# A change to a kernel

A Trainium2 kernel in raw Bass. Each change is traced through the code before it is run; then its result is given, and at the end why.

## The inputs

From the reference program:

~~~python
D_MODEL = 1024
BATCH = 1
SEQ = 256
DEPTH = 2
CONV_WIDTH = D_MODEL
CONV_K = 3
POOL_WIDTH = D_MODEL
POOL_GROUPS = 4
POOL_WINDOWS = (2, 4, 8, 16)
N_HEADS = 16
N_KV_HEADS = 4
HEAD_DIM = D_MODEL // N_HEADS
WINDOW = 128
BLOCK = 128
N_BUCKETS = 32
MAX_DISTANCE = 128
N_BRANCHES = 3
D_FF = -(-8 * D_MODEL // (3 * 256)) * 256
EPS = 1e-6
NEG_INF = -1e30
Q_WIDTH = N_HEADS * HEAD_DIM
KV_WIDTH = N_KV_HEADS * HEAD_DIM
IN_SIZES = (CONV_WIDTH, CONV_WIDTH, CONV_WIDTH, POOL_WIDTH, Q_WIDTH, KV_WIDTH, KV_WIDTH,
            D_MODEL, D_MODEL, D_MODEL)
IN_TOTAL = sum(IN_SIZES)
DEPTH_2 = 1
HG_HEADS = 4
HG_HD = 128
HG_WIDTH = HG_HEADS * HG_HD
HG_CHUNK = 64
NSA_HEADS = 8
NSA_KV_HEADS = 2
NSA_HD = 64
NSA_GROUP = NSA_HEADS // NSA_KV_HEADS
NSA_WIDTH = NSA_HEADS * NSA_HD
NSA_KV_WIDTH = NSA_KV_HEADS * NSA_HD
N_BRANCH = 3
CMP_BLOCK = 32
CMP_STRIDE = 16
CMP_HIDDEN = 256
SLC_BLOCK = 64
SLC_TOPK = 16
SLC_Q_CHUNK = 64
WIN = 512
WIN_Q_BLOCK = 128
ROPE_DIM = NSA_HD // 4
def setup_inputs(seed=0):
    out = dict(first_inputs(seed))
    for name, value in second_inputs(seed + 1).items():
        if name != "x":
            out[name + "_2"] = value
    return out
def setup_inputs(seed=0):
    import zlib
    import numpy as np
    out = dict(_drawn_inputs(seed))
    spreads = {}
    factors = {'pool_scale': 4.122,
     'attn_sink': 27.697,
     'g_ffn': 2.9,
     'g_final': 2.683,
     'norm1_g_2': 6.708,
     'hg_norm_g_2': 21.408,
     'q_norm_g_2': 91.269,
     'k_norm_g_2': 29.9,
     'pe_cmp_2': 200.0,
     'norm2_g_2': 19.899,
     'conv_b_2': 20.029}
    for name, (base, spread) in spreads.items():
        noise = np.random.default_rng([zlib.crc32(name.encode()), seed]).standard_normal(out[name].shape)
        drawn = base * np.exp(spread * noise) if base else spread * noise
        out[name] = __import__('jax').numpy.asarray(drawn.astype(out[name].dtype))
    for name, factor in factors.items():
        out[name] = (out[name] * factor).astype(out[name].dtype)
    return out
~~~

## The kernel

This version passes the check below. Parts that the changes do not touch are left out, as marked.

~~~python
from contextlib import ExitStack
import math
import numpy as np
import concourse.bass as bass
from concourse import mybir
F32 = mybir.dt.float32
F32R = mybir.dt.float32r
I32 = mybir.dt.int32
ALU = mybir.AluOpType
ACT = mybir.ActivationFunctionType
AX = mybir.AxisListType
P = 128
T = 256
NT = T // P
D = 1024
KT = D // P
L = 2
H1, KV1, HD = 16, 4, 64
PAIRS1 = H1 // 2
UNITS1 = PAIRS1 * NT
# ... lines 21 to 26 stand in the diff
EPS = 1e-6
NEG = -1e30
CHUNK = 2048
RING = 4
F_MIN = 2.0 ** -63
ROUND = 1.5 * 2.0 ** 23
TWO_PI = (6.28125, float(np.float32(1.934051513671875e-3)), 2 * math.pi - 6.28125 - 1.934051513671875e-3)
PI_LOW = 3.1415925
HG = 4
H2 = 8
NCMP = (T - 32) // 16 + 1
UNITS2 = 3 * (H2 // 2)
LEVELS = [1, 2, 4, 8, 16, 32, 64]
PADW = 16
PW = T + 2 * PADW
LAYER_JOBS = (
    [("v", 0), ("k", 0)] + [("q", j) for j in range(4)] + [("kd", 0), ("kd", 1)]
    + [(n, j) for j in range(4) for n in ("c", "x", "b")]
    + [(n, j) for j in range(4) for n in ("ga", "wa")]
# ... lines 46 to 52 left out
JOB = {job: k for k, job in enumerate(LAYER_JOBS)}
ACT_JOBS = [x for x in LAYER_JOBS if x[0] in ("k", "v", "c", "u", "ga", "gp", "gt")]
DVE_JOBS = [x for x in LAYER_JOBS if x[0] in ("q", "kd", "x", "b", "wa", "wp", "wt", "gate", "up")]
ATT_STEPS = UNITS1 + 3
ATT_EARLY = [JOB["c", 0] + i for i in (2, 3, 5, 6, 8, 9, 11)] + [JOB["ga", 0] + i for i in range(7)]
ATT_LAYER = ([{k: i for i, k in enumerate(ATT_EARLY + [JOB["gp", j] for j in range(4)] + [JOB["wp", 3]])}]
             + [{k: i for i, k in enumerate([JOB["c", 0]] + ATT_EARLY + [JOB["gp", j] for j in range(4)])}] * (L - 1))
# ... lines 60 to 62 left out
ADA_AT = {k: a for a, k in enumerate([JOB["gt", j] for j in range(4)] + list(range(JOB["gate", 1], NJOBS)))}
assert len(ADA_AT) == ADA_L
GATES = [("ga", j) for j in range(4)] + [("gp", j) for j in range(4)] + [("gt", j) for j in range(4)] \
    + [("gate", j) for j in range(FJ)]
def ffn_order(first, second):
    out = []
    for j in range(FJ):
        out += [(first, j), (second, j)]
        if 0 < j < FJ - HELD:
            out.append(("down", j - 1))
    return out + [("down", j) for j in range(FJ - 1 - HELD, FJ)]
def layer_stream(l):
    ffn = ffn_order("gate", "up")[1:]
    cut = ffn.index(("down", 4)) + 1
    ahead = (l + 1, "v", 0) if l + 1 < L else (L, "nq", 0)
    second = [] if l + 1 < L else [(L, "nq", 1)]
    later = ffn.index(("down", 5)) + 1
    return [(l, *c) for c in (
        [("v", 0)] * (l == 0) + [("k", 0)] + [("q", j) for j in range(4)]
        + [(n, j) for j in range(4) for n in ("c", "x", "b")]
        + [(n, j) for j in range(4) for n in ("ga", "wa")]
# ... lines 84 to 88 left out
STREAM = [x for l in range(L) for x in layer_stream(l)] + [(L, *c) for c in (
# ... lines 90 to 93 left out
    + ffn_order("fa", "fv"))]
# ... lines 95 to 98 left out
AHEAD = [(l, "gate", 0) for l in range(L)] + [(l, "v", 0) for l in range(1, L)] + [(L, "nq", 0), (L, "nq", 1), (L, "out", 3), (L, "fa", 0)]
# ... lines 100 to 104 left out
BLOCK2_JOBS = (
# ... lines 106 to 108 left out
    + [(n, j) for j in range(FJ) for n in ("fa", "fv")]
# ... lines 110 to 112 left out
HG_STEPS = 2 + len(LEVELS)
NQ, NK = H2, 6
# ... lines 115 to 129 left out
def kernel_body(nc, x_in, stream, ada, params, consts, masks, positions, rel_bias,
                      onehot, inv_count, sink, bias_rows, rows_in, c_in, norm_rows, out):
    with ExitStack() as ctx:
        def sb(name, shape, dt=F32):
            return ctx.enter_context(nc.sbuf_tensor(name, shape, dt))
        def sem(name):
            return ctx.enter_context(nc.semaphore(name))
# ... lines 137 to 156 left out
        sinks = sb("sinks", [P, L * H1])
        invc = sb("invc", [P, 4 * 16])
        rel_bias_sb = sb("rel_bias_sb", [33, H1])
# ... lines 160 to 170 left out
        q_first = nc.alloc_sbuf_tensor_at("q_first", [P, H1 // 2, T], F32R, offset=arena_at + 4 * Q_FIRST)
        q_last = nc.alloc_sbuf_tensor_at("q_last", [P, H1 // 2, T], F32R, offset=arena_at + 4 * Q_LAST)
# ... lines 173 to 191 left out
        bias_t = one(H1, 3 * P)
        ao_first = one(PAIRS1 // 2, T)
        ao_last = one(H1 // 2, T)
# ... lines 195 to 211 left out
        def q_heads(j, odd):
            a = 4 * j % (H1 // 2) + odd
            return (q_first if j < 2 else q_last), slice(HD * odd, HD * (odd + 1)), \
                slice(HD * (1 - odd), HD * (2 - odd)), slice(a, a + 3, 2)
# ... lines 216 to 266 left out
        fy = arena[:, 8 * HG * T:8 * HG * T + 6 * T].rearrange("p (a b c) -> p a b c", a=3, b=2)
# ... lines 268 to 274 left out
        beside = {"gate": feed.rearrange("p a k t -> p a (k t)"),
                  "v": v_beside[:, :, :], "nq": nq_beside[:, :, :],
                  "out": nq_beside[:, :, :], "fa": fa_beside[:, :, :]}
# ... lines 278 to 285 left out
        bias_dram = nc.dram_tensor("bias_by_distance", (H1 * SHIFTS * (SKEW + 1),), F32, kind="Internal").ap()
# ... lines 287 to 293 left out
        def stat(u, row, groups):
            return st[:, u % 2, 4 * row:4 * row + groups]
# ... lines 296 to 301 left out
            at, w = PARAMS[name]
            return prm[:, at + a:at + (w if n is None else a + n)]
        def cc(name, a=0, n=None):
            at, w = CONSTS[name]
            return cst[:, at + a:at + (w if n is None else a + n)]
        ident = cc("ident")
        def layer_params(l):
            return prmc("layer", 48 * l, 8), prmc("layer", 48 * l + 8, 8), prmc("layer", 48 * l + 16, 8), \
                prmc("layer", 48 * l + 24, 24)
        w_loaded = [sem(f"w_loaded{i}") for i in range(RING)]
        small_loaded = sem("small_loaded")
        tables_in = sem("tables_in")
        bias_loaded = sem("bias_loaded")
        x_loaded = [sem("x_loaded0"), sem("x_loaded1")]
        block2_loaded = sem("block2_loaded")
        first_loaded = sem("first_loaded")
        first_tables = sem("first_tables")
        ada_loaded = [sem("ada_loaded0"), sem("ada_loaded1")]
# ... lines 320 to 326 stand in the diff
        mod_ready = sem("mod_ready")
        mod_out = sem("mod_out")
        x_ready = sem("x_ready")
        sq_ready = sem("sq_ready")
        var_ready = sem("var_ready")
        xs_ready = sem("xs_ready")
        x_turned = sem("x_turned")
        std_ready = sem("std_ready")
        h_ready = sem("h_ready")
        tile_done = sem("tile_done")
        tile_turned = sem("tile_turned")
        tile_high = sem("tile_high")
        tile_ready = sem("tile_ready")
        tok_ready = sem("tok_ready")
        tok_turned = sem("tok_turned")
        gain_in = sem("gain_in")
        xg_ready = sem("xg_ready")
        x_scaled = sem("x_scaled")
# ... lines 345 to 351 left out
        job_done = sem("job_done")
# ... lines 353 to 365 left out
        down_used = sem("down_used")
# ... lines 367 to 440 left out
        fa_read = sem("fa_read")
# ... lines 442 to 444 left out
        fsig = sem("fsig")
# ... lines 446 to 455 left out
        def release2(job):
            n, j = job
            if n in ("fa", "fv"):
                return fa_read, 2 * j + (n == "fv") + 1
            return act_evac, L * len(ACT_JOBS) + EVACUATED.index(job) + 1
        def chunk_read(x):
            l, n, j = x
            if n == "down":
                return down_used, l * FJ + j + 1
            k = (JOB["wp", 3] if n == "wp" else JOB[n, j]) if l < L else BJ[n, j]
            return job_done, l * NJOBS + k + 1
        def loaded(x):
            return w_loaded[AT[x] % RING], (AT[x] // RING + 1) * 16
        row_bank = [[JOB["wt", 2 * n + i] % 4 for i in range(NT)] for n in range(2)]
        def x_quarter(q):
            return x[:, q[0], q[1] * 2 * T:(q[1] + 1) * 2 * T]
        def reader_of_gate(i, l):
            n, j = GATES[i]
            if n == "ga":
# ... lines 475 to 480 left out
        FFN_BANK = {"gate": 2, "up": 0, "fa": 0, "fv": 2}
# ... lines 482 to 507 left out
                for s in range(RING):
                    src = stream[it * RING + s]
                    sp.wait_ge(wl_ready, it * (2 * RING) + 2 * (s + 1 - RING))
                    sp.dma_start(ring[:, s, :], src).then_inc(w_loaded[s], 16)
            for g in range(looped, NCHUNKS):
                sp.wait_ge(wl_ready, 2 * (g - RING + 1))
                if STREAM[g - RING] in UNSPLIT:
                    sp.wait_ge(cmp_used, UNSPLIT.index(STREAM[g - RING]) // 2 + 1)
                sp.dma_start(ring[:, g % RING, :], stream[g]).then_inc(w_loaded[g % RING], 16)
            for i, q in enumerate(QUARTERS["rows"]):
                sp.wait_ge(out_ready, i + 1)
                sp.dma_start(out[q[0] * P:(q[0] + 1) * P, q[1] * 2 * T:(q[1] + 1) * 2 * T], x_quarter(q)) \
                    .then_inc(out_done, 16)
            sp.wait_ge(out_done, 64)
        @block.gpsimd
        def _(pool):
            pool.wait_ge(bias_sb, 1)
            by_distance = S1.rearrange("p u h s -> p (u h s)")[0:H1, 0:SKEW]
# ... lines 526 to 537 stand in the diff
                pool.dma_start(dst, src).then_inc(block2_loaded, 16)
            pool.wait_ge(c_sig, 2)
            pool.dma_start(gain[:, :], norm_rows[0].partition_broadcast(P)).then_inc(gain_in, 16)
            row_at = {10: 1, ADA_L + 2: 2, ADA_L + 10: 3}
            for a in range(NADA):
                if a in row_at:
                    i = row_at[a]
                    pool.wait_ge(xs_ready, 4 * i + 4)
                    pool.dma_start(gain[:, :], norm_rows[i].partition_broadcast(P)).then_inc(gain_in, 16)
                if a % ADA_L == 0:
                    pool.wait_ge(s_done, (a // ADA_L + 1) * UNITS1)
                if a >= 2:
                    pool.wait_ge(ada_summed, a - 1)
                pool.dma_start(ada_ring[:, a % 2, :], ada[a]).then_inc(ada_loaded[a % 2], 16)
            pool.wait_ge(x_ready, 8 * L + 4)
            for a in (SC, hid4, V4, kcmp):
                pool.memset(a, 0.0).then_inc(zeroed, 1)
            pool.wait_ge(job_done, L * NJOBS + BJ["nq", 1] + 1)
# ... lines 556 to 567 left out
        def _(pe):
# ... lines 569 to 591 left out
            def product(out_, a, b, first, last):
                pe.matmul(out_, a[0], b[0], start=first, stop=False)
                pe.matmul(out_, a[0], b[1], start=False, stop=False)
                return pe.matmul(out_, a[1], b[0], start=False, stop=last)
            def project(b, c, rhs, ready={}, at=0, kts=KT, parts=(0, 1)):
                w = [chunk(c, T, part) for part in range(2)]
                to, cols = ([a(m) for m in range(2)] for a in (lambda m: bank[b][:, m * T:(m + 1) * T],
                                                               lambda m: slice(m * P, (m + 1) * P)))
# ... lines 600 to 641 left out
            def tile_lows(b, c, at, last):
                w = chunk(c, T, 1)
                for m in range(2):
                    for k in range(KT):
                        if m == 0 and k % 4 == 0:
                            split_wait(c, k // 4)
                        mm = pe.matmul(bank[b + m][:, T + at.start:T + at.stop], w[:, k, m * P:(m + 1) * P], h[:, 0, k, at],
                                       start=False, stop=last and k == KT - 1)
                return mm
            def project_rows(c, lhs, half, banks, ready={}, parts=(0, 1), ks=range(4)):
                k0 = 4 * half
                w = [chunk(c, 2 * T, part) for part in range(2)]
                for i in parts:
                    at = slice(i * P, (i + 1) * P)
                    for k in ks:
# ... lines 657 to 663 left out
                for i in parts:
                    at = slice(i * P, (i + 1) * P)
                    for k in ks:
# ... lines 667 to 670 left out
                return mm
            def pairs_of(semaphore, base):
                return {2 * j: (semaphore, base + j + 1) for j in range(KT // 2)}
            def project_tokens(b, c, parts=(0, 1), kts=range(KT), ready={}):
                w = [chunk(c, T, part) for part in range(2)]
                for m in parts:
                    to, at = bank[b][:, m * T:(m + 1) * T], slice(m * P, (m + 1) * P)
                    for k in kts:
                        if m == 0 and k % 4 == 0:
                            high_wait(c, k // 4)
                        if (m, k) in ready:
                            pe.wait_ge(*ready[m, k])
                        for part in range(2):
                            pe.matmul(to, h[:, part, k, at], w[0][:, k, :], start=k + part == 0, stop=False)
                    for k in kts:
                        if m == 0 and k % 4 == 0:
                            split_wait(c, k // 4)
                        mm = pe.matmul(to, h[:, 0, k, at], w[1][:, k, :], start=False, stop=k == KT - 1)
# ... lines 689 to 695 stand in the diff
                        at = slice(i * P, (i + 1) * P)
                        for k in ks:
                            if i == 0 and 0 in halves_:
                                (split_wait if which else high_wait)(c, k)
                            place = 2 * (j % FEED) + k
                            for n in halves_:
                                cols = slice(n * 2 * T, (n + 1) * 2 * T)
                                for part in range(1 if which else 2):
# ... lines 704 to 711 stand in the diff
                project_tokens(bs[0], (l, *first), (0,), ready=rows_in_)
                project_tokens(bs[1], (l, *second), (0,), range(4))
                turn_tile(t + 1, 1, turned)
                project_tokens(bs[1], (l, *second), (0,), range(4, KT))
                project_tokens(bs[0], (l, *first), (1,), ready=rows_in_).then_inc(job_done, 1)
                project_tokens(bs[1], (l, *second), (1,)).then_inc(job_done, 1)
            def turn_pairs(b, source):
                for m in range(2):
                    for i in range(NT):
                        mm = pe.transpose(bank[b][:, m * T + i * P:m * T + (i + 1) * P], source(m, i), ident)
                return mm
            pe.wait_ge(bias_loaded, 48)
            pe.matmul(bank[4][0:H1, :], rel_bias_sb[:, :], onehot_sb, start=True, stop=True).then_inc(bias_psum, 1)
            for l in range(L):
                def scores(i):
                    p, n = divmod(i, NT)
                    if i == 0:
                        pe.wait_ge(dve_evac, l * len(DVE_JOBS) + dve_count(("kd", 1)))
                    if i >= 1:
                        pe.wait_ge(s_read, l * UNITS1 + i)
                    for hh in range(2):
                        head = 2 * p + hh
                        q_ = (q_first if head < H1 // 2 else q_last)[:, head % (H1 // 2), n * P:(n + 1) * P]
# ... lines 735 to 759 left out
                for k, (name, j) in enumerate(LAYER_JOBS):
# ... lines 761 to 796 left out
                    elif name == "wo":
                        project_rows(c, h, 1, row_bank[1], parts=(1,), ks=(0, 1))
                        turn_tile(2 * l + 1, 0, (4, 5))
                        mm = project_rows(c, h, 1, row_bank[1], parts=(1,), ks=(2, 3))
# ... lines 801 to 805 left out
                    elif (name, j) == ("gate", 1):
                        project_both(FFN_BANK[name], c, (0,))
                        pe.wait_ge(tok_ready, l + 1)
                        turn_pairs(JOB["up", 0] % 4, lambda m, i: tmp[:, i, m * P:(m + 1) * P]).then_inc(tok_turned, 1)
# ... lines 810 to 814 left out
                    mm.then_inc(job_done, 1)
                    if name == "up" and j < FJ - HELD:
                        pe.wait_ge(act_ready, l * FJ + j)
                        down((l, "down", j - 1), j - 1).then_inc(down_used, 1)
# ... lines 819 to 826 left out
                for j in range(FJ - 1 - HELD, FJ - 2):
                    pe.wait_ge(act_ready, l * FJ + j + 1)
                    down((l, "down", j), j).then_inc(down_used, 1)
                pe.wait_ge(act_ready, l * FJ + FJ - 1)
                down((l, "down", FJ - 2), FJ - 2, (0,))
                pe.wait_ge(act_ready, l * FJ + FJ)
                if l == L - 1:
                    for a in range(2):
                        down((l, "down", FJ - 1), FJ - 1, (0,), halves_=(a,)).then_inc(quarter_done, 1)
                    for a in range(2):
                        mm = down((l, "down", FJ - 2), FJ - 2, (1,), halves_=(a,))
                        if a == 1:
                            mm.then_inc(down_used, 1)
                            turn_tile(2 * L, 0, (4, 5))
                        mm = down((l, "down", FJ - 1), FJ - 1, (1,), halves_=(a,))
                        mm.then_inc(quarter_done if a == 0 else down_used, 1)
                    continue
                down((l, "down", FJ - 1), FJ - 1, (0,)).then_inc(tile_done, 1)
                down((l, "down", FJ - 2), FJ - 2, (1,)).then_inc(down_used, 1)
                down((l, "down", FJ - 1), FJ - 1, (1,), (0,))
                turn_tile(2 * l + 2, 0, (4, 5))
                down((l, "down", FJ - 1), FJ - 1, (1,), (1,)).then_inc(down_used, 1)
                if l + 1 < L:
                    two_token_jobs(((l + 1, ("v", 0)), (l + 1, ("k", 0))), (JOB["v", 0] % 4, JOB["k", 0] % 4), 2 * l + 1, (6, 7))
            def level(i):
# ... lines 852 to 855 left out
                last = i == HG_STEPS - 1
                for hd in range(HG):
                    for m in range(1 if last else 2):
                        q_, k_ = (hq, hk) if i == 0 else (hqh, hkh)
                        mm = pe.matmul(bank[6 + hd // 2][:, (hd % 2 * 2 + m) * P:(hd % 2 * 2 + m + 1) * P],
                                       k_[:, hd, m * P:(m + 1) * P],
                                       q_[:, hd, (1 if last else m) * P:(2 if last else m + 1) * P],
                                       start=True, stop=True)
                mm.then_inc(level_done, 1)
            def rows(name, j, lhs, half, banks, ready={}, parts=(0, 1)):
                mm = project_rows((L, name, j), lhs, half, banks, ready, parts)
                if 1 in parts:
                    mm.then_inc(job_done, 1)
            def columns_of(name, j, b, parts=(0, 1)):
                mm = project(b, (L, name, j), h, parts=parts)
                if 1 in parts:
                    mm.then_inc(job_done, 1)
            def tokens_of(name, j, b, parts):
                mm = project_tokens(b, (L, name, j), parts)
                if 1 in parts:
                    mm.then_inc(job_done, 1)
# ... lines 877 to 946 left out
            def scores2(q):
# ... lines 948 to 951 left out
                for a, p in enumerate(ps):
                    for br in range(2):
                        at = (2 * a + br) * K
                        for hh in range(2):
                            r = slice(hh * HD, (hh + 1) * HD)
# ... lines 957 to 986 left out
            def hg_output():
                pe.wait_ge(level_read, HG_STEPS)
                pe.wait_ge(*release2(("hi", 1)))
                for hd in range(HG):
                    at = slice(hd * P, (hd + 1) * P)
# ... lines 992 to 1005 left out
            project_rows((L, "nq", 1), h, 1, (0, 1), kt_rows(0), parts=(0,), ks=(0, 1))
            turn_tile(2 * L, 1, (6, 7))
            project_rows((L, "nq", 1), h, 1, (0, 1), parts=(0,), ks=(2, 3))
            pe.wait_ge(*kt_rows(1)[0])
            project_rows((L, "nq", 0), h, 0, (0, 1), parts=(1,)).then_inc(job_done, 1)
            pe.wait_ge(*kt_rows(1)[4])
            project_rows((L, "nq", 1), h, 1, (0, 1), parts=(1,)).then_inc(job_done, 1)
# ... lines 1013 to 1090 left out
            project_rows((L, "out", 2), feed, 1, (4, 5), parts=(1,)).then_inc(job_done, 1)
            project_rows((L, "out", 3), feed, 1, (6, 7), parts=(1,), ks=(0, 1))
            turn_tile(2 * L + 1, 0, (4, 6))
            project_rows((L, "out", 3), feed, 1, (6, 7), parts=(1,), ks=(2, 3)).then_inc(job_done, 1)
# ... lines 1095 to 1097 left out
            def first_lows(name, a, b, last=True):
                return tile_lows(FFN_BANK[name], (L, name, 0), slice(a, b), last)
            for half in range(2):
                first_highs("fa", 0, half)
                first_highs("fv", 0, half)
            turn_tile(2 * L + 1, 1, (5, 7))
            first_lows("fa", 0, P, False)
            first_highs("fa", 1, 0)
            first_highs("fv", 1, 0)
            first_highs("fa", 1, 1)
            first_lows("fa", P, T).then_inc(job_done, 1)
            first_highs("fv", 1, 1)
            first_lows("fv", 0, T).then_inc(job_done, 1)
            for k, (name, j) in enumerate(BLOCK2_JOBS):
                if name not in ("fa", "fv") or j == 0:
                    continue
                pe.wait_ge(pair_read, 2 * (j - 1) + (name == "fv") + 1)
                project_both(FFN_BANK[name], (L, name, j)).then_inc(job_done, 1)
                if name == "fv" and 1 <= j < FJ - HELD:
                    pe.wait_ge(act_ready, L * FJ + j)
                    down((L, "down", j - 1), j - 1).then_inc(down_used, 1)
            for j in range(FJ - 1 - HELD, FJ - 1):
# ... lines 1120 to 1128 stand in the diff
                act.dma_start(dst, src).then_inc(bias_loaded, 16)
            def split_high(x, halves_=(0, 1)):
                if 0 in halves_:
                    act.wait_ge(*loaded(x))
                    if x in BEFORE:
                        act.wait_ge(*chunk_read(BEFORE[x]))
                if x == (0, "v", 0):
                    act.wait_ge(*loaded(x))
                for half in halves_:
                    n = slice(half * CHUNK // 2, (half + 1) * CHUNK // 2)
                    act.copy(split_of(x)[:, 0, n], ring[:, AT[x] % RING, n]).then_inc(wh_ready, 1)
            def next_high(x, halves_=(0, 1)):
                if x in NEXT:
                    split_high(NEXT[x], halves_)
            def square(k, order, i):
                q = QUARTERS[order][i]
                if k == 0:
                    act.wait_ge(x_loaded[q[0]], 16)
# ... lines 1147 to 1154 left out
            def norm_stats(k, order):
# ... lines 1156 to 1158 left out
                if k == 0:
                    act.wait_ge(bias_psum, 1)
                    act.activation(S1.rearrange("p u h s -> p (u h s)")[0:H1, 0:512], bank[4][0:H1, :], ACT.Copy,
# ... lines 1162 to 1189 left out
            for l in range(L):
# ... lines 1191 to 1216 left out
                for k, (name, j) in enumerate(LAYER_JOBS):
                    if name == "gate" and 2 <= j <= FJ - HELD:
                        next_high((l, "down", j - 2))
                    src = halves(k % 4)
                    if (l, name, j) == (0, "ga", 0):
# ... lines 1222 to 1225 left out
                    if (name, j) in ACT_JOBS or name in ("q", "kd") or (name, j) == ("gate", 0):
                        act.wait_ge(job_done, l * NJOBS + k + 1)
                    elif name in ("gate", "up") and j >= 1:
                        act.wait_ge(job_done, l * NJOBS + k + 1)
# ... lines 1230 to 1241 left out
                    elif name == "q":
                        for odd in range(2):
                            q_, own, _, heads = q_heads(j, odd)
                            e = act.copy(q_[own, heads, :], src[own])
# ... lines 1246 to 1296 left out
                for j in range(FJ - 1 - HELD, FJ - 2):
                    next_high((l, "down", j))
                load_sqrt()
                if l + 1 < L:
# ... lines 1301 to 1303 left out
                    next_high((l, "down", FJ - 2))
# ... lines 1305 to 1308 left out
                    next_high((l, "down", FJ - 1))
# ... lines 1310 to 1325 left out
            next_high((L - 1, "down", FJ - 2), (0,))
# ... lines 1327 to 1331 left out
            next_high((L - 1, "down", FJ - 2), (1,))
            final_moved(1, 1)
            next_high((L - 1, "down", FJ - 1))
# ... lines 1335 to 1339 left out
            def job_wait(name, j):
                act.wait_ge(job_done, L * NJOBS + BJ[name, j] + 1)
# ... lines 1342 to 1350 left out
            def forget(j, b):
                job_wait("hf", j)
                pairs = slice(2 * j, 2 * j + 2)
                act.activation(hsig[:, pairs, :], halves(b), ACT.Sigmoid)
                act.activation(hk[:, pairs, :], halves(b), ACT.Sigmoid, scale=-1.0).then_inc(act_evac, 1)
            def queries(j, b):
                job_wait("hq", j)
                pairs = slice(2 * j, 2 * j + 2)
# ... lines 1359 to 1396 left out
            split_high((L, "hf", 1), halves_=(0,))
# ... lines 1398 to 1404 left out
            split_high((L, "hf", 1), halves_=(1,))
# ... lines 1406 to 1413 left out
            split_high((L, "hq", 1), halves_=(0,))
            forget(1, 5)
            split_high((L, "hq", 1), halves_=(1,))
            act.wait_ge(qk_turned, 2)
            for i in range(NT):
                src, at = bank[2 + i].rearrange("p (a t) -> p a t", a=4), slice(i * P, (i + 1) * P)
# ... lines 1420 to 1425 left out
            split_high((L, "vv", 0), halves_=(0,))
            query_exp(1)
            split_high((L, "vv", 0), halves_=(1,))
# ... lines 1429 to 1438 left out
            split_high((L, "hi", 0), halves_=(0,))
            act.wait_ge(ng_done, 1)
            act.activation(ng_turn, bank[4][0:24, 0:T], ACT.Tanh, scale=0.5).then_inc(ng_sig, 1)
            split_high((L, "hi", 0), halves_=(1,))
# ... lines 1443 to 1446 left out
            split_high((L, "hi", 1), halves_=(0,))
# ... lines 1448 to 1450 left out
            split_high((L, "hi", 1), halves_=(1,))
# ... lines 1452 to 1459 left out
            for g in range(2):
                half, at = slice(g * HD, (g + 1) * HD), slice(g * NCMP, (g + 1) * NCMP)
                act.copy(kcmp[half, at], bank[2][half, at])
            for i in range(4):
                rows_ = slice(32 * i, 32 * i + 32)
# ... lines 1465 to 1476 left out
            split_high((L, "hg", 1), halves_=(0,))
            key_exp(6)
            exps2(2)
            split_high((L, "hg", 1), halves_=(1,))
# ... lines 1481 to 1483 left out
            split_high((L, "out", 0), halves_=(0,))
# ... lines 1485 to 1487 left out
            split_high((L, "out", 0), halves_=(1,))
# ... lines 1489 to 1519 left out
            split_high((L, "out", 3), halves_=(0,))
            copy_turned2(10)
            split_high((L, "out", 3), halves_=(1,))
            split_high((L, "out", 2), halves_=(0,))
            copy_turned2(11)
            split_high((L, "out", 2), halves_=(1,))
            copy_mix(1)
            split_high((L, "fa", 0))
            split_high((L, "fv", 0))
# ... lines 1529 to 1531 left out
            deviation(5, 0)
            tile_moved(2 * L, 0, 0, (4, 6), gmod[:, 1, :], mod[:, 24:32])
            tile_moved(2 * L, 0, 1, (4, 6), gmod[:, 1, :], mod[:, 24:32])
            square(5, "rows", 2)
            square(5, "rows", 3)
            deviation(5, 1)
            next_high((L, "out", 2), (0,))
            tile_moved(2 * L, 1, 0, (5, 7), gmod[:, 1, :], mod[:, 24:32])
            tile_moved(2 * L, 1, 1, (5, 7), gmod[:, 1, :], mod[:, 24:32])
            next_high((L, "out", 2), (1,))
            for k, (name, j) in enumerate(BLOCK2_JOBS):
                if name not in ("fa", "fv"):
                    continue
                if name == "fa" and 2 <= j <= FJ - HELD:
                    next_high((L, "down", j - 2))
                act.wait_ge(job_done, L * NJOBS + k + 1)
                half = int(name == "fv")
                if j >= 1:
# ... lines 1550 to 1555 stand in the diff
                for m in range(2):
                    f = half * (FF // P) + 2 * j + m
# ... lines 1558 to 1566 stand in the diff
        def _(dve):
            steps = [0]
            def link(ins):
                steps[0] += 1
                ins.then_inc(dve_step, 1)
                dve.wait_ge(dve_step, steps[0])
            def stt(out_, a, s, b, op0=ALU.mult, op1=ALU.add):
                return dve.scalar_tensor_tensor(out_, a, s, b, op0, op1)
            def halves(b):
                return bank[b].rearrange("p (a b) -> p a b", a=2)
            def low(out_, value, high):
                return dve.tensor_tensor(out_, value, high.bitcast(F32), ALU.subtract)
            def split_low(x, half_=None):
                for half in range(2) if half_ is None else (half_,):
                    n = slice(half * CHUNK // 2, (half + 1) * CHUNK // 2)
                    dve.wait_ge(wh_ready, AT[x] * 2 + half + 1)
                    low(split_of(x)[:, 1, n], ring[:, AT[x] % RING, n], split_of(x)[:, 0, n]).then_inc(wl_ready, 1)
            def next_low(x, half_=None):
# ... lines 1585 to 1603 left out
            def scaled(k):
                for i in range(NT):
                    inverse(k, i)
                    for a in range(2):
                        part = slice(a * 2 * T, (a + 1) * 2 * T)
                        dve.tensor_scalar(xs[:, i, part], x[:, i, part], inv_dev[:, i:i + 1], None, ALU.mult).then_inc(xs_ready, 1)
            def scaled_tile(k, i):
                inverse(k, i)
                dve.wait_ge(gain_in, 16 * k)
                for a in range(2):
                    part = slice(a * 2 * T, (a + 1) * 2 * T)
                    stt(xs[:, i, part], x[:, i, part], inv_dev[:, i:i + 1], gain[:, part], op1=ALU.mult).then_inc(xs_ready, 1)
            def tile_low(t, i, a, banks):
                at = slice(i * P, (i + 1) * P)
# ... lines 1618 to 1624 left out
            def low_part(n, b0, g, shift=None, kts=range(KT)):
                for kt in kts:
# ... lines 1627 to 1630 left out
                    else:
                        split_value(h, slice(kt, kt + 1), moved[:, kt % 2:kt % 2 + 1, :]).then_inc(h_ready, 1)
            def normalise(k, n, b0, order, g, shift=None):
                rms(k, order)
                scaled(k)
                low_part(n, b0, g, shift)
            for l in range(L):
                g_mix, g_ffn, p_scale, conv_w = layer_params(l)
                sink_sb = sinks[:, l * H1:(l + 1) * H1]
                if l == 0:
                    rms(0, "rows")
                    scaled(0)
                    split_low((0, "v", 0), 0)
                    dve.wait_ge(first_tables, 32)
                    low_part(0, 0, g_mix, kts=range(0, 4))
                    split_low((0, "v", 0), 1)
                    low_part(0, 0, g_mix, kts=range(4, KT))
                    split_low((0, "k", 0))
                def softmax_in(i):
                    p, n = divmod(i, NT)
                    u = i % 2
                    dve.wait_ge(s_done, l * UNITS1 + i + 1)
# ... lines 1653 to 1660 stand in the diff
                            S1[:, u, hh, :], bank[4 + hh][:, 0:T], bias_t[:, 2 * p + hh, k0:k0 + T], HD ** -0.5,
                            sink_sb[:, 2 * p + hh:2 * p + hh + 1], ALU.add, ALU.max, mx[:, u, hh:hh + 1])
                    ins.then_inc(s_read, 1)
                    dve.wait_ge(s_read, l * UNITS1 + i + 1)
                    dve.tensor_tensor(sm[:, u, :], sink_sb[:, 2 * p:2 * p + 2], mx[:, u, :], ALU.subtract)
                    dve.tensor_scalar(nm[:, u, :], mx[:, u, :], -1.0, None, ALU.mult).then_inc(negmax, 1)
                def softmax_out(i):
                    u = i % 2
                    dve.wait_ge(exp_done, l * UNITS1 + i + 1)
                    link(dve.tensor_tensor(rd[:, u, :], rs[:, u, :], es[:, u, :], ALU.add))
                    link(dve.reciprocal(rd[:, u, :], rd[:, u, :]))
                    for hh in range(2):
                        ins = dve.tensor_scalar(S1[:, u, hh, :], S1[:, u, hh, :], rd[:, u, hh:hh + 1], None, ALU.mult)
                    ins.then_inc(p_ready, 1)
                for k, (name, j) in enumerate(LAYER_JOBS):
                    if 1 <= ATT_LAYER[l].get(k, ATT_STEPS) <= UNITS1:
                        softmax_out(ATT_LAYER[l][k] - 1)
                    if name == "gate" and 2 <= j <= FJ - HELD:
                        next_low((l, "down", j - 2))
                    src = halves(k % 4)
                    pair = slice(2 * j, 2 * j + 2)
                    if (l, name, j) == (0, "ga", 0):
# ... lines 1683 to 1687 left out
                    if name in ("x", "b", "wa", "wp", "wt") or (name, j) in (("wo", 1), ("up", 0)):
                        dve.wait_ge(job_done, l * NJOBS + k + 1)
                    if name == "q":
                        dve.wait_ge(q_high, l * 4 + j + 1)
                        for odd in range(2):
                            q_, own, other, heads = q_heads(j, odd)
                            ins = low(q_[other, heads, :], src[own], q_[own, heads, :])
# ... lines 1695 to 1720 left out
                    elif name == "u":
# ... lines 1722 to 1732 left out
                        for n, e in enumerate((slice(0, 8), slice(T - 8, T))):
# ... lines 1734 to 1738 left out
                        for n, e in enumerate((slice(0, 8), slice(T - 8, T))):
# ... lines 1740 to 1742 left out
                    elif name == "wa":
                        i = GATES.index(("ga", j))
                        dve.wait_ge(act_evac, l * len(ACT_JOBS) + act_count(("ga", j)))
                        gated(merged[:, pair, :], sig[:, i % 4], src).then_inc(dve_evac, 1)
                    elif name == "wp":
# ... lines 1748 to 1751 left out
                        for m in range(2):
                            row = merged[:, 2 * j + m, :]
                            ins = stt(row, tmp[:, m, :], p_scale[:, 2 * j + m:2 * j + m + 1], row)
                        link(ins)
                    elif name == "gt":
                        if j == 0:
                            dve.wait_ge(job_done, l * NJOBS + JOB["wp", 3] + 1)
# ... lines 1759 to 1770 left out
                    elif (name, j) == ("wo", 2):
# ... lines 1772 to 1778 left out
                        dve.wait_ge(job_done, l * NJOBS + JOB["wo", 3] + 1)
# ... lines 1780 to 1796 left out
                    elif name == "up":
                        dve.wait_ge(dve_evac, l * len(DVE_JOBS) + dve_count(("gate", j)))
                        if j == 0:
                            stt(tmp, tmp, 0.5, src, op1=ALU.mult).then_inc(tok_ready, 1)
                            dve.wait_ge(tok_turned, l + 1)
                            split_value(feed, slice(0, 2), src).then_inc(act_ready, 1)
                            dve.wait_ge(act_ready, l * FJ + 1)
                            dve.sem_inc(dve_evac, 1)
                        else:
# ... lines 1806 to 1813 left out
                            if j >= FEED:
                                dve.wait_ge(down_used, l * FJ + j - FEED + 1)
                            at = 2 * (j % FEED)
                            split_value(feed, slice(at, at + 2), tmp).then_inc(act_ready, 1)
# ... lines 1818 to 1838 left out
                for j in range(FJ - 1 - HELD, FJ - 2):
                    next_low((l, "down", j))
                dve.wait_ge(ada_summed, (l + 1) * ADA_L)
                link(dve.tensor_copy(mod[:, l * ADA_L:(l + 1) * ADA_L], mod_l[:, :]))
                if l + 1 < L:
# ... lines 1844 to 1849 left out
                    next_low((l, "down", FJ - 2), 0)
                    tile_low(t, 0, 0, (4, 5))
                    dve.wait_ge(down_used, l * FJ + FJ)
# ... lines 1853 to 1855 left out
                    next_low((l, "down", FJ - 2), 1)
                    variance(k, "rows", 1)
                    scaled_tile(k, 1)
                    next_low((l, "down", FJ - 1), 0)
                    tile_low(t, 1, 0, (6, 7))
                    tile_low(t, 1, 1, (6, 7))
                    next_low((l, "down", FJ - 1), 1)
# ... lines 1863 to 1867 left out
            def final_in(i, a):
                dve.wait_ge(*((quarter_done, 2 * i + a + 1) if (i, a) != (1, 1) else (down_used, L * FJ)))
# ... lines 1870 to 1874 left out
            def final_out(i):
                one_ = slice(i, i + 1)
# ... lines 1877 to 1889 left out
                for a in range(2):
                    part = slice(a * 2 * T, (a + 1) * 2 * T)
                    dve.tensor_scalar(xs[:, i, part], xs[:, i, part], inv2[:, one_], None, ALU.mult).then_inc(xs_ready, 1)
            def final_x(i):
                for a in range(2):
                    part = slice(a * 2 * T, (a + 1) * 2 * T)
# ... lines 1896 to 1904 left out
            def tile_split(n, i, a):
                if n == 1 or i == a:
                    dve.wait_ge(kt_moved, 2 * n + (i if n == 0 else 2 * i + a) + 1)
                kts, at = slice(4 * a, 4 * a + 4), slice(i * P, (i + 1) * P)
# ... lines 1909 to 1924 left out
            next_low((L - 1, "down", FJ - 2))
            next_low((L - 1, "down", FJ - 1))
            final_x(0)
            final_x(1)
            dve.wait_ge(job_done, L * NJOBS)
# ... lines 1930 to 1948 left out
            dve.wait_ge(job_done, L * NJOBS + BJ["nq", 1] + 1)
# ... lines 1950 to 2018 left out
            def rope(at, count):
                heads = slice(at, at + count)
                for i in range(NT):
                    for b in range(2):
                        ins = dve.tensor_tensor(crossed[:, i, heads, b, :], y[:, i, heads, 8 * (1 - b):8 * (2 - b)],
                                                rope_sin[:, i, heads, b, :], ALU.mult)
                link(ins)
                for i in range(NT):
                    ins = dve.tensor_tensor(y[:, i, heads, 0:ROPE].rearrange("p h (b d) -> p h b d", b=2),
                                            y[:, i, heads, 0:ROPE].rearrange("p h (b d) -> p h b d", b=2),
                                            rope_cos[:, i, heads, :, :], ALU.mult)
                link(ins)
                for i in range(NT):
                    for b, op in ((0, ALU.subtract), (1, ALU.add)):
                        part = y[:, i, heads, 8 * b:8 * b + 8]
                        ins = dve.tensor_tensor(part, part, crossed[:, i, heads, b, :], op)
                ins.then_inc(y_ready, 1)
            def gathered(kv):
                for par in range(2):
                    half = slice(par * HD, (par + 1) * HD)
                    row = (kcd if kv == 0 else vcd)[half].rearrange("p g (n a b) -> p a g n b", a=8, b=2)[:, :, :, :, par]
                    for far in range(2):
                        pe_ = prmc("pe", kv * 16 + far * 8, 8)[half, :].unsqueeze(2).broadcast_to([HD, 8, NCMP])
                        for g in range(2):
                            ins = dve.tensor_tensor(Z[half, kv, far * 8:far * 8 + 8, g * NCMP:(g + 1) * NCMP],
                                                    row[:, :, g, far:far + NCMP], pe_, ALU.add)
# ... lines 2045 to 2077 left out
            def softmax2_in(u):
# ... lines 2079 to 2084 left out
                for g in range(groups):
                    at = slice(g * width, (g + 1) * width)
# ... lines 2087 to 2107 left out
            def low_mix(p):
                dve.wait_ge(mix_high, p + 1)
                two_ = slice(HG + 2 * p, HG + 2 * p + 2)
# ... lines 2111 to 2275 left out
            split_low((L, "fa", 0))
# ... lines 2277 to 2281 left out
            def out_scaled(i):
                inverse(5, i)
                for a in range(2):
                    part = slice(a * 2 * T, (a + 1) * 2 * T)
                    dve.tensor_scalar(xs[:, i, part], x[:, i, part], inv_dev[:, i:i + 1], None, ALU.mult).then_inc(xs_ready, 1)
            def out_done_(j):
                return job_done, L * NJOBS + BJ["out", j] + 1
            split_low((L, "fv", 0), 0)
# ... lines 2290 to 2292 left out
            split_low((L, "fv", 0), 1)
# ... lines 2294 to 2306 left out
            for k, (name, j) in enumerate(BLOCK2_JOBS):
                if name not in ("fa", "fv"):
                    continue
                if name == "fa" and 2 <= j <= FJ - HELD:
                    next_low((L, "down", j - 2))
                if name in ("fa", "fv"):
                    half, b = int(name == "fv"), FFN_BANK[name]
# ... lines 2314 to 2317 left out
                if name in ("fa", "fv"):
                    half = int(name == "fv")
                    dve.wait_ge(fa_lin, 2 * j + half + 1)
                    for tap in (1, 0):
                        for m in range(2):
                            f = half * (FF // P) + 2 * j + m
                            d = 2 - tap
                            ins = stt(fy[:, half, m, d:T], conv_sum[:, half, m, 0:T - d],
                                      prmc("conv_w2", 44 * tap + f, 1), fy[:, half, m, d:T])
                        if tap:
                            link(ins)
                    ins.then_inc(fa_read, 1)
                if name == "fv":
                    dve.wait_ge(fa_read, 2 * j + 2)
                    dve.wait_ge(fsig, j + 1)
                    link(dve.tensor_tensor(fy[:, 0], fy[:, 0], fy[:, 2], ALU.mult))
                    link(dve.tensor_tensor(fy[:, 0], fy[:, 0], fy[:, 1], ALU.mult))
                    if j >= FEED:
                        dve.wait_ge(down_used, L * FJ + j - FEED + 1)
                    at = 2 * (j % FEED)
                    split_value(feed, slice(at, at + 2), fy[:, 0]).then_inc(act_ready, 1)
            for j in range(FJ - 1 - HELD, FJ):
                next_low((L, "down", j))
            dve.wait_ge(row_loaded, 32)
            for i, q in enumerate(QUARTERS["rows"]):
                half = gain[:, q[1] * 2 * T:(q[1] + 1) * 2 * T]
                dve.wait_ge(down_used, L * FJ + FJ + i)
# ... lines 2345 to 2354 left out
def shape_constants():
# ... lines 2356 to 2364 left out
    last = np.arange(NCMP) * 16 + 31
    ok = last[None, None] <= t[:, :, None]
# ... lines 2367 to 2386 left out
    return dict(consts=c, masks=masks, onehot=onehot, inv_count=(np.float32(1.0) / ends).reshape(-1),
                bias_rows=np.full((1, H1), NEG, np.float32))
# ... lines 2389 to 2394 left out
def lay_out_stream(a):
    out = np.empty((NCHUNKS, P, CHUNK), np.float32)
    for l in range(L):
        w = a["w_in"][l]
        parts = {"b": by_columns(w, 0, D), "c": by_columns(w, D, D), "x": by_columns(w, 2 * D, D),
                 "u": by_columns(w, 3 * D, D), "q": by_columns(w, 4 * D, D), "k": by_columns(w, 5 * D, T),
                 "v": by_columns(w, 5 * D + T, T), "ga": by_columns(w, 5 * D + 2 * T, D),
# ... lines 2402 to 2406 left out
                 "down": by_rows(a["w_down"][l])}
# ... lines 2408 to 2417 left out
    heads = w_out[HG * P:].reshape(2, 4, HD, D).transpose(1, 0, 2, 3).reshape(H2 * HD, D)
    quarters = by_quarters(np.concatenate([w_out[0:HG * P], heads], 0))
    parts = {"hq": by_columns(w, 0, 512), "hf": by_columns(w, 512, 512), "hi": by_halves((1024, 512)),
# ... lines 2421 to 2424 left out
             "out": [quarters[i] for i in (0, 2, 1, 3)], "fa": by_columns(a["w_up_2"][0], 0, FF),
             "fv": by_columns(a["w_up_2"][0], FF, FF), "down": by_rows(a["w_down_2"][0])}
# ... lines 2427 to 2459 left out
def lay_out_rows(a):
    heads = [a["q_norm_g_2"][0]] * NQ + [a["k_norm_g_2"][0, i] for i in (0, 0, 0, 0, 1, 1, 2, 2)]
    return np.concatenate([g[0:ROPE] for g in heads] + [a["hg_norm_g_2"][0]])
# ... lines 2463 to 2481 left out
~~~

## The check

Each version is built for the chip and then run in the instruction-level simulator with its race detector on. The run must end, and the outputs must be finite and agree with the reference within bounds. A version can fail by a data race, a semaphore race, a deadlock, NaN or inf, wrong values, a read of memory that it has not written, or a refusal by the build. The simulator fills memory that was never written with NaN and refuses most reads of bytes that still belong to an earlier tile.

## Change 1, to the kernel above

~~~diff
--- before.py
+++ after.py
@@ -21,6 +21,7 @@
 WINDOW = 128
 SKEW = 512
 SHIFTS = 16
+BIAS_HEADS = 4
 FF = 2816
 FJ = FF // T
 HELD = 2
@@ -320,7 +321,7 @@
         bias_psum = sem("bias_psum")
         bias_sb = sem("bias_sb")
         bias_out = sem("bias_out")
-        bias_in = sem("bias_in")
+        bias_in = [sem(f"bias_in{g}") for g in range(H1 // BIAS_HEADS)]
         c_loaded = sem("c_loaded")
         c_sig = sem("c_sig")
         row_loaded = sem("row_loaded")
@@ -526,12 +527,21 @@
             pool.dma_start(bias_dram.rearrange("(h q n) -> h q n", h=H1, q=SHIFTS)[:, :, 0:SKEW],
                            by_distance.unsqueeze(1).broadcast_to([H1, SHIFTS, SKEW])).then_inc(bias_out, 16)
             pool.wait_ge(bias_out, 16)
-            for q0 in range(0, P, SHIFTS):
-                pool.dma_start(bias_t[q0:q0 + SHIFTS], bass.AP(bias_dram.tensor, P - 1 - q0, [
-                    [SKEW, SHIFTS], [SHIFTS * (SKEW + 1), H1], [1, 3 * P]])).then_inc(bias_in, 16)
-            pool.wait_ge(bias_in, 16 * (P // SHIFTS))
+            def bias_group(g):
+                heads, row = slice(BIAS_HEADS * g, BIAS_HEADS * (g + 1)), SHIFTS * (SKEW + 1)
+                for q0 in range(0, P, SHIFTS):
+                    pool.dma_start(bias_t[q0:q0 + SHIFTS, heads], bass.AP(bias_dram.tensor, BIAS_HEADS * g * row + P - 1 - q0, [
+                        [SKEW, SHIFTS], [row, BIAS_HEADS], [1, 3 * P]])).then_inc(bias_in[g], 16)
+            bias_group(0)
+            pool.wait_ge(job_done, JOB["c", 0])
+            bias_group(1)
+            pool.wait_ge(job_done, JOB["x", 1])
+            bias_group(2)
             pool.wait_ge(job_done, JOB["x", 2])
             pool.dma_start(c_row, c_in.partition_broadcast(P)).then_inc(c_loaded, 16)
+            pool.wait_ge(job_done, JOB["b", 3])
+            bias_group(3)
+            pool.wait_ge(job_done, JOB["ga", 2])
             pool.dma_start(pos_sb[:, :], positions.rearrange("a (n p) -> p (a n)", p=P),
                            allow_slow_non_contiguous=True).then_inc(block2_loaded, 16)
             for dst, src in ((rows_sb[:, :], rows_in.partition_broadcast(P)), (pair_mask[:, :, :], masks)):
@@ -689,7 +699,7 @@
                 return mm
             def tile_rows(t):
                 return {(i, 4 * a): (tile_ready, 4 * t + 2 * i + a + 1) for i in range(NT) for a in range(2)}
-            def down(c, j, parts=(0, 1), ks=range(2), halves_=range(2)):
+            def down(c, j, parts=(0, 1), ks=range(2), halves_=range(2), weights=(0, 1)):
                 w = [chunk(c, D, part) for part in range(2)]
                 def each(which, last):
                     for i in parts:
@@ -704,8 +714,9 @@
                                     mm = pe.matmul(bank[4 + 2 * i + n], feed[:, part, place, at], w[which][:, k, cols],
                                                    start=j + k + part + which == 0, stop=last and j == FJ - 1 and k == 1)
                     return mm
-                each(0, False)
-                return each(1, True)
+                for which in weights:
+                    mm = each(which, which == 1)
+                return mm
             def two_token_jobs(names, bs, t, turned):
                 (l, first), (_, second) = names
                 rows_in_ = tile_rows(t)
@@ -1120,9 +1131,13 @@
                 pe.wait_ge(act_ready, L * FJ + j + 1)
                 down((L, "down", j), j).then_inc(down_used, 1)
             pe.wait_ge(act_ready, L * FJ + FJ)
-            for i in range(NT):
-                for a in range(2):
-                    down((L, "down", FJ - 1), FJ - 1, (i,), halves_=(a,)).then_inc(down_used, 1)
+            last = (L, "down", FJ - 1)
+            for a in range(2):
+                down(last, FJ - 1, (0,), halves_=(a,), weights=(0,))
+            for a in range(2):
+                down(last, FJ - 1, (0,), halves_=(a,), weights=(1,)).then_inc(down_used, 1)
+            for a in range(2):
+                down(last, FJ - 1, (1,), halves_=(a,)).then_inc(down_used, 1)
         @block.scalar
         def _(act):
             for dst, src in ((rel_bias_sb[0:32, :], rel_bias), (rel_bias_sb[32:33, :], bias_rows), (onehot_sb, onehot)):
@@ -1550,6 +1565,9 @@
                     act.wait_ge(fa_read, 2 * (j - 1) + half + 1)
                 act.copy(conv_sum[:, half], cross_part(FFN_BANK[name])).then_inc(conv_cross, 1)
                 next_high((L, name, j))
+                if name == "fv":
+                    act.wait_ge(fa_read, 2 * j + 1)
+                    act.activation(fy[:, 2], fy[:, 0], ACT.Sigmoid).then_inc(fsig, 1)
                 act.wait_ge(pair_read, 2 * j + half + 1)
                 if j >= 1:
                     act.wait_ge(act_ready, L * FJ + j)
@@ -1558,9 +1576,6 @@
                     e = act.activation(fy[:, half, m, :], conv_sum[:, half, m, :], ACT.Identity,
                                        bias=prmc("conv_b2", f, 1), scale=prmc("conv_w2", 88 + f, 1))
                 e.then_inc(fa_lin, 1)
-                if name == "fa":
-                    act.wait_ge(fa_read, 2 * j + 1)
-                    act.activation(fy[:, 2], fy[:, 0], ACT.Sigmoid).then_inc(fsig, 1)
             for j in range(FJ - 1 - HELD, FJ):
                 next_high((L, "down", j))
         @block.vector
@@ -1653,8 +1668,9 @@
                     if i >= 2:
                         dve.wait_ge(pt_done, l * UNITS1 + i - 1)
                     if i == 0:
-                        dve.wait_ge(bias_in, 16 * (P // SHIFTS))
                         dve.wait_ge(small_loaded, 32)
+                    if l == 0:
+                        dve.wait_ge(bias_in[2 * p // BIAS_HEADS], 16 * (P // SHIFTS))
                     k0 = P * (1 - n)
                     for hh in range(2):
                         ins = dve.tensor_tensor_reduce(
~~~

### Trace

1. The diff, hunk by hunk.
- `BIAS_HEADS = 4` is added.
- `bias_in` becomes four semaphores.
- The Pool queue loads `bias_t` in four groups of four heads. It drops its own wait on `bias_in`, interleaves `job_done` waits, and moves the block-2 table loads behind `job_done >= JOB["ga", 2]`.
- `down` gains `weights` and loops over it.
- The last down chunk (banks 4..7) is reordered for part 0.
- ACT's sigmoid into `fy[:, 2]` moves from the `fa` to the `fv` trip.
- `softmax_in` waits on `bias_in[2 * p // BIAS_HEADS]` for every unit of layer 0.

2. Addresses of the group loads. `row` = 16·513 = 8208, equal to the old head step `SHIFTS * (SKEW + 1)`. Group g starts at 4g·8208 + 127 - q0, with steps [512,16], [8208,4], [1,384]. The destination `bias_t[q0:q0+16, 4g:4g+4]` is 16×4×384, the same shape. For g=3, q0=112 the start is 98496+15 and the last element is 98511+15·512+3·8208+383 = 131198, below 16·8208 = 131328. Together the four groups cover heads 0..15. The partition comes from dim 0 on the SBUF side, as the Trainium skill's DMA page requires. The largest position in a head's block is 127+7680+383 = 8190, and the old load read the same set.

3. Are the sources written? `pool.wait_ge(bias_out, 16)` remains ahead of `bias_group(0)`. The other groups are issued later on that queue, so all of them follow the full completion of the `bias_dram` write.

4. Semaphore counts. Each `bias_in[g]` receives 8 DMAs of 16, a total of 128, and the wait is for 16·(128//16) = 128. Only the complete sum meets it, so increments from several DMAs in flight cannot satisfy it early. The hazard of shared DMA semaphores that the Trainium skill's DMA page describes applies to partial counts, and none is used here.

5. Which group does each unit need? Unit i has p = i//2 and reads heads 2p and 2p+1. The group is 2p//4: units 0..3 → 0, 4..7 → 1, 8..11 → 2, 12..15 → 3. Unit 15 has p=7, so 14//4 = 3, with heads 14 and 15 in group 3. Head 2p+1 never leaves the group, because 2p is even and the group size is 4. In layer 1 no wait is made, but DVE has already passed all four waits in layer 0. `small_loaded` is still waited for at i==0.

6. Can the gates deadlock? From `LAYER_JOBS`: v=0, k=1, q=2..5, kd=6,7, c0=8, x0=9, b0=10, c1=11, x1=12, b1=13, c2=14, x2=15, b2=16, c3=17, x3=18, b3=19, ga0=20, wa0=21, ga1=22, wa1=23, ga2=24. Layer 0's attention steps sit at k = 10, 11, 13, 14, 16, 17, 19, then 20..26, then the gp jobs and `JOB["wp", 3]`. Unit 4 belongs to step 4 (k=16), unit 8 to step 8 (k=21) and unit 12 to step 12 (k=25). Group 1 needs `job_done` 8, which means jobs 0..7. Group 2 needs 12, meaning jobs 0..11. Group 3 needs 19, meaning jobs 0..18. Each gate is met before the step that first uses its group, so no gate depends on a unit waiting for that same group. PE increments `job_done` once per job.

7. What if the wait for 24 holds back a load that jobs up to 23 need? `c_in` is issued at 15, before group 3 and the wait for 24. The (0,"ga",0) code on ACT and DVE, whose lines are left out, sits at k=20, so a use of `c_row` there finds the load already issued. After the wait for 24 come `pos_sb`, `rows_sb`, `pair_mask` (tables named for block 2), the gain rows and the ada ring. The first ada load already waits for `s_done` = 16, which is later than 24. The readers of `block2_loaded` are in left-out lines. The printed lines put no such reader in layer 0's first 24 jobs.

8. What did the removed Pool wait guard? It kept the queue from going on before `bias_t` had landed. DVE is the printed reader of `bias_t`, and it has its own waits. The S1 alias is a second concern: `by_distance` lives in S1, and unit 0 writes S1. DVE writes it after `bias_in[0] >= 128`, which follows `bias_out >= 16`, so the source read is over. The later Pool memsets wait for `x_ready >= 8L+4`, after DVE's attention waits. A late group landing while DVE reads another group touches other heads' bytes.

9. `down` with the default `weights=(0, 1)` runs `each(0, False)` then `each(1, True)`, as before. `mm` is bound in both.

10. The last chunk. The calls are part 0 half 0 high, half 1 high, half 0 low (increment), half 1 low (increment), then part 1 half 0 and half 1. `high_wait` fires in the first call, where i==0 and 0 is in `halves_`. `split_wait` fires in the third, also half 0. Half 1 low comes after it in the queue. Bank 4 receives highs then lows, bank 5 likewise, and `start` is false since j=10. The Trainium skill's TensorE page says matmuls complete in program order, so the first increment means that bank 4 is finished. `down_used` reaches L·FJ+FJ, then +1, +2, +3, matching DVE's wait for `L * FJ + FJ + i`. The order of quarters (0,0), (0,1), (1,0), (1,1) is kept. After the first increment PE writes bank 5 and then 6 and 7, never 4, so the reader of bank 4 does not collide. The new local `last` hides nothing printed: `each`, `product`, `tile_lows`, `level` and `first_lows` bind their own.

11. The sigmoid. At `fv` trip j ACT waits for `fa_read >= 2j+1`. DVE's `fa` trip j raises it after `fa_lin >= 2j+1`, which ACT issued in its `fa` trip. That trip also already did `next_high` for (fa, j) and (down, j-2). DVE can therefore get there without anything ACT now does after the sigmoid. ACT's fv `conv_cross` comes before the wait too.

12. Could `fy[:, 2]` be overwritten while it is read? Its reader is DVE's first multiply of `fv` j-1, closed by `link`, and DVE reaches `fa` j's increment only afterwards. For j=1, `fa_read >= 3` follows the multiply of j=0. `fy[:, 0]` is next written by DVE after `fsig >= j+1`, and by ACT in `fa` j+1 after `act_ready >= L*FJ+j+1`. Thus the sigmoid reads the convolved value. `fsig` is raised once per j, 11 in all, as before. The sigmoid comes before the fv linear step, so DVE's fv `fa_lin` wait follows it without a cycle.

13. Build questions. Three semaphores are added, and the full total cannot be formed from the printed lines. No SBUF or PSUM allocation changes. The operands are kinds already legal for their engines.

14. Weighing. The riskiest new access is DVE's read of `bias_t` heads 12..15 from unit 12 on. It is closed by `dve.wait_ge(bias_in[2 * p // BIAS_HEADS], 16 * (P // SHIFTS))`, with the load gated only on jobs 0..18. What remains open is a left-out early reader of `block2_loaded` and the semaphore total. The forecast is a pass.

Verdict before the run: it passes the check (chance of passing: 90 in 100).

### Result

The version passed the check. It also gave the right result on a Trainium2 chip.

## Why change 1 passed

A near version failed with a semaphore race:

~~~text
SemaphoreRace: DVE (I-12452) waits for semaphore $117 bias_in >= 128, which can be met by Pool (I-220) (incremented it to 16), Pool (I-221) (incremented it to 32), Pool (I-222) (incremented it to 48), Pool (I-223) (incremented it to 64), Pool (I-224) (incremented it to 80), Pool (I-225) (incremented it to 96), Pool (I-226) (incremented it to 112), Pool (I-227) (incremented it to 128) and also by Pool (I-229) (incremented it to 144), Pool (I-230) (incremented it to 160), Pool (I-231) (incremented it to 176), Pool (I-232) (incremented it to 192), Pool (I-233) (incremented it to 208), Pool (I-234) (incremented it to 224), Pool (I-235) (incremented it to 240), Pool (I-236) (incremented it to 256 [cut]
~~~

From that version to this one:

~~~diff
--- before.py
+++ after.py
@@ -322,5 +322,5 @@
         bias_sb = sem("bias_sb")
         bias_out = sem("bias_out")
-        bias_in = sem("bias_in")
+        bias_in = [sem(f"bias_in{g}") for g in range(H1 // BIAS_HEADS)]
         c_loaded = sem("c_loaded")
         c_sig = sem("c_sig")
@@ -532,5 +532,5 @@
                 for q0 in range(0, P, SHIFTS):
                     pool.dma_start(bias_t[q0:q0 + SHIFTS, heads], bass.AP(bias_dram.tensor, BIAS_HEADS * g * row + P - 1 - q0, [
-                        [SKEW, SHIFTS], [row, BIAS_HEADS], [1, 3 * P]])).then_inc(bias_in, 16)
+                        [SKEW, SHIFTS], [row, BIAS_HEADS], [1, 3 * P]])).then_inc(bias_in[g], 16)
             bias_group(0)
             pool.wait_ge(job_done, JOB["c", 0])
@@ -1671,5 +1671,5 @@
                         dve.wait_ge(small_loaded, 32)
                     if l == 0:
-                        dve.wait_ge(bias_in, 16 * (P // SHIFTS) * (2 * p // BIAS_HEADS + 1))
+                        dve.wait_ge(bias_in[2 * p // BIAS_HEADS], 16 * (P // SHIFTS))
                     k0 = P * (1 - n)
                     for hh in range(2):
~~~

The easiest break is DVE reading `bias_t` heads before their load has landed, because Pool no longer waits for the loads and issues the groups one after another. Two lines keep it right: `.then_inc(bias_in[g], 16)` and `dve.wait_ge(bias_in[2 * p // BIAS_HEADS], 16 * (P // SHIFTS))`. Each semaphore receives only its own group's 8 DMAs, 8·16 = 128. A wait for 128 is therefore met only by all eight.

The near version put all four groups on one `bias_in` and waited for 128, 256, 384 and 512. Its message shows the wait for 128 met by Pool I-220 to I-227, and also by Pool I-229 to I-236, which carry the count to 256. Those eight are group 1, which the Pool queue issues next. Between the two sets stands only `pool.wait_ge(job_done, JOB["c", 0])`, which counts PE jobs and says nothing about whether group 0 has landed.

The message reports the ambiguous wait, and the Trainium skill's DMA page gives the rule behind it: when DMAs in flight share a semaphore, a later DMA's early engine completions can fill the count, so loads that can be in flight together and are waited for separately need separate semaphores. Here that becomes one semaphore per group, waited for at its full total. The near version on a chip: not run.

The trace in hindsight. Step 4 decided it: 8·16 = 128 on each `bias_in[g]`, so only the complete sum meets the wait. Step 5 ties each unit's heads to the right group, 0..3 for units 0..15. Step 6 places units 4, 8 and 12 at k = 16, 21 and 25, but the call sites of `scores` and `softmax_in` are left out, so that placement is an inference. Step 7 rested on left-out readers of `block2_loaded` and on the left-out (0,"ga",0) code, and step 13 on a semaphore total that cannot be formed. The build and the simulator pass settle these for this version: no cycle, no early read reported, enough semaphores. The separate chip run gave the right result.

To carry over. When one batch of DMA loads is split into groups that are waited for separately and nothing waits for one group to land before the next is issued, check that each group has its own semaphore and that every wait asks for that group's full total.
